# A change to a kernel

A Trainium2 kernel in raw Bass. Each change is traced through the code before it is run; then its result is given, and at the end why.

## The inputs

From the reference program:

~~~python
D_MODEL = 1024
BATCH = 1
SEQ = 512
DEPTH = 1
HEAD_DIM = 64
NA_HEADS = 8
NA_WIDTH = NA_HEADS * HEAD_DIM
NA_ROWS = 8
NA_COLS = 16
GRID_W = 64
DIL_PAIRS = ((128, 1), (512, 4), (2048, 16))
NB_GROUPS = len(DIL_PAIRS)
NB_HEADS_PER_GROUP = 4
NB_HEADS = NB_GROUPS * NB_HEADS_PER_GROUP
NB_WIDTH = NB_HEADS * HEAD_DIM
ALIBI_MAX_EXP = 8.0
LOCAL_QBLOCK = 64
D_FF = 2816
N_IN = 3 * NA_WIDTH + 3 * NB_WIDTH + 2 * D_MODEL
NORM_EPS = 1e-6
ATTN_SCALE = HEAD_DIM ** -0.5
DEPTH_2 = 2
CHUNK = 64
Q_BLOCK = 128
N_MIXERS = 4
GW = D_MODEL // N_MIXERS
HG = GW // HEAD_DIM
CG = GW // HG
DQ = HEAD_DIM // 2
RW_DECAY_RANK = 32
RW_A_RANK = 32
RW_GATE_RANK = 64
RW_GN_EPS = 64e-5
SG_CHUNK = 128
FFN_CONV = 3
ROPE_THETA = 10000.0
EPS = 1e-6
NEG_INF = -1e30
A_SIZES = [GW, GW, GW, RW_DECAY_RANK, RW_A_RANK, RW_GATE_RANK]
B_SIZES = [GW, GW, GW]
C_SIZES = [GW, GW]
D_SIZES = [GW, GW, GW, HG]
GROUP_COLS = [sum(A_SIZES), sum(B_SIZES), sum(C_SIZES), sum(D_SIZES)]
def setup_inputs(seed=0):
    out = dict(first_inputs(seed))
    for name, value in second_inputs(seed + 1).items():
        if name != "x":
            out[name + "_2"] = value
    return out
def setup_inputs(seed=0):
    import zlib
    import numpy as np
    out = dict(_drawn_inputs(seed))
    spreads = {}
    factors = {'ffn2_post_g': 3.532,
     'ada_b_2': 2.67,
     'norm1_g_2': 4.674,
     'norm2_g_2': 4.237,
     'rw_w0_2': 4.168,
     'rw_w_up_2': 4.879,
     'rw_a0_2': 8.0,
     'rw_k_k_2': 200.0,
     'rw_k_a_2': 8.0,
     'rw_ln_g_2': 64.0,
     'rw_ln_b_2': 200.0,
     'df_lam_q1_2': 43.882,
     'df_lam_k1_2': 42.815,
     'df_lam_q2_2': 8.0,
     'df_lam_k2_2': 64.0,
     'df_q_g_2': 8.0,
     'df_k_g_2': 8.0,
     'df_sub_g_2': 200.0,
     'sg_b_2': 23.163,
     'sg_ln_g_2': 35.69,
     'sg_ln_b_2': 64.0,
     'fx_q_g_2': 67.842,
     'fx_k_g_2': 65.933,
     'fx_f_b_2': 34.454,
     'ffn_conv_b_2': 22.806}
    for name, (base, spread) in spreads.items():
        noise = np.random.default_rng([zlib.crc32(name.encode()), seed]).standard_normal(out[name].shape)
        drawn = base * np.exp(spread * noise) if base else spread * noise
        out[name] = jnp.asarray(drawn.astype(out[name].dtype))
    for name, factor in factors.items():
        out[name] = (out[name] * factor).astype(out[name].dtype)
    return out
~~~

## The kernel

This version passes the check below. Parts that the changes do not touch are left out, as marked.

~~~python
from contextlib import ExitStack, contextmanager
import numpy as np
import concourse.bass as bass
from concourse import mybir
F32 = mybir.dt.float32
F32R = mybir.dt.float32r
ALU = mybir.AluOpType
ACT = mybir.ActivationFunctionType
AX = mybir.AxisListType
P = 128
T = 512
NT = T // P
D = 1024
KD = D // P
FF = 2816
KF = FF // P
HD = 64
EPS = 1e-6
NEG = -1e30
RAW = 4
HI = 4
LO = 2
PRIME = 64
AHEAD = 2
BT = 896
class Counts:
    def __init__(self, known):
        self.known, self.names, self.value = known, {}, {}
        self.scope, self.stream, self.now = "", "", 0
    def bind(self, sems):
        self.sems = sems
    def of(self, stream, i, name):
        return f"{stream}.{i}/{name}"
    def turn(self, stream, i):
        self.stream, self.now = stream, i
    @contextmanager
    def layer(self, l):
        self.scope = f"L{l}."
        yield l
        self.scope = ""
    def mark(self, sem, name):
        self.value[sem] = self.value.get(sem, PRIME) + 1
        self.names[self.scope + name] = (sem, self.value[sem])
        if self.stream:
            self.names[self.scope + self.of(self.stream, self.now, name)] = (sem, self.value[sem])
        return self.sems[sem], 1
    def done(self, name, back=0):
        if not self.known or back > self.now:
            return self.sems["pe"], PRIME
        full = self.scope + name
        if self.stream:
            turn = self.scope + self.of(self.stream, self.now - back, name)
            full = turn if turn in self.known else full
        sem, value = self.known[full if full in self.known else name]
        return self.sems[sem], value
    def mine(self, sem):
        return self.sems[sem], self.value.get(sem, PRIME)
def pack(w):
    a, b = w.shape
    return w.reshape(a // P, P, b // P, P).transpose(2, 1, 0, 3).reshape(b // P, P, a)
def by_time(x, n):
    return x[:, n * P:n * P + P]
def grid_order(x):
    return x.rearrange("p (r n c) -> p r n c", n=NT, c=16)
def block_order(x):
    return x.rearrange("p (n r c) -> p r n c", n=NT, c=16)
def by_class(x, n):
    return x.rearrange("p (i r) -> p r i", r=NT)[:, n, :]
def columns(v):
    return np.asarray(v).reshape(-1, P).T
class Stream:
    def __init__(self, name, first, passes, chunks, per_layer=0):
        self.name, self.first, self.passes, self.chunks = name, first, passes, chunks
        self.body, self.per_layer = len(chunks), per_layer
        assert passes == 1 or self.body % RAW == 0
        self.end = first + passes * self.body
    def number(self, i, j, layer):
        return i * self.body + (self.first + j) + (layer * self.per_layer if self.per_layer else 0)
    def turn(self, i, j, layer):
        return i * (self.body // RAW) + (self.first + j) // RAW + (
            layer * (self.per_layer // RAW) if self.per_layer else 0)
class Machine:
    def __init__(self, nc, ctx, m):
# ... lines 84 to 90 stand in the diff
        self.landed = [sem(f"weights_landed{s}") for s in range(RAW)]
        self.hi_made, self.lo_made = sem("weight_hi_made"), sem("weight_lo_made")
        self.chunk_done = sem("chunk_multiplied")
        self.const_landed = sem("constants_landed")
        self.x_landed, self.stored = [sem(f"x_landed{q}") for q in range(4)], sem("output_stored")
        self.c_landed = sem("c_landed")
# ... lines 97 to 112 stand in the diff
        self.top += -(-size // 32) * 32
        assert self.top <= self.nc.sbuf_usable_end, (name, self.top)
        return t
    def need(self, eng, *names):
        for name in names:
            eng.wait_ge(*self.m.done(name))
    def alias(self, name, shape, dt, offset):
        return self.nc.alloc_sbuf_tensor_at(name, shape, dt, offset=offset)
    def sp_stream(self, sp, s, arrays, layer=0, part=None, after=None, each=None, late=None):
        def one(i, j):
            arr, per, off, kt = s.chunks[j]
            slot = (s.first + j) % RAW
            sp.wait_ge(self.lo_made, s.number(i, j, layer) + (PRIME + 1 - RAW))
            index = i * per + off
            if s.per_layer:
                index = index + layer * (arrays[arr].shape[0] // 2)
            sp.dma_start(self.raw[slot][:, 0:kt * P], arrays[arr][index]).then_inc(self.landed[slot], 16)
            if after is not None and j == 3:
                after(i)
            if late is not None and j == 7:
                late(i)
            if each is not None and i == 0:
                each(j)
        if part is None:
            self.run(sp, s, one)
        elif part == "head":
            self.run(sp, s, one, 0, 1)
        else:
            self.run(sp, s, one, 1)
    def run(self, eng, s, one, first=0, after=None):
        for i in range(first, s.passes if after is None else after):
            self.m.turn(s.name, i)
            for j in range(s.body):
                one(i, j)
        self.m.turn("", 0)
    def act_hi(self, act, s, i, j, layer=0):
        slot = (s.first + j) % RAW
        act.wait_ge(self.landed[slot], s.turn(i, j, layer) * 16 + 16)
        act.wait_ge(self.chunk_done, s.number(i, j, layer) + (PRIME + 1 - HI))
        act.activation(self.whi[slot][:, :], self.raw[slot][:, :], ACT.Copy).then_inc(self.hi_made, 1)
    def pool_stream(self, pool, s, layer=0, part=None, head=0):
        def one(i, j):
            kt = s.chunks[j][3]
            slot, lo = (s.first + j) % RAW, (s.first + j) % LO
            pool.wait_ge(self.hi_made, s.number(i, j, layer) + (PRIME + 1))
            pool.wait_ge(self.chunk_done, s.number(i, j, layer) + (PRIME + 1 - LO))
            pool.tensor_tensor(self.wlo[lo][:, 0:kt * P], self.raw[slot][:, 0:kt * P],
                               self.whi[slot][:, 0:kt * P].bitcast(F32), ALU.subtract).then_inc(self.lo_made, 1)
        if part is not None:
            for j in part:
                one(0, j)
        else:
            for j in range(head, s.body):
                one(0, j)
            self.run(pool, s, one, 1)
    def chunk_ready(self, eng, s, i, j, layer=0):
        eng.wait_ge(self.chunk_done, s.number(i, j, layer) + (PRIME + 1))
    def pe_tile(self, pe, s, j, k, bank, hi, lo, first, last):
        wh, wl = self.whi[(s.first + j) % RAW], self.wlo[(s.first + j) % LO]
        b = slice(k * P, k * P + P)
        pe.matmul(bank[:, :], wh[:, b], hi[:, k, :], start=first, stop=False)
        pe.matmul(bank[:, :], wh[:, b], lo[:, k, :], start=False, stop=False)
        return pe.matmul(bank[:, :], wl[:, b], hi[:, k, :], start=False, stop=last)
    def pe_chunk(self, pe, s, i, j, bank, hi, lo, layer=0, first=True, last=True, tiles=None, order=None):
        order = range(s.chunks[j][3]) if order is None else order
        pe.wait_ge(self.lo_made, s.number(i, j, layer) + (PRIME + 1))
        for n, k in enumerate(order):
            if tiles is not None:
                for name in [tiles(k)] if isinstance(tiles(k), str) else tiles(k):
                    pe.wait_ge(*self.m.done(name))
            ins = self.pe_tile(pe, s, j, k, bank, hi, lo, first and n == 0, last and n == len(order) - 1)
        ins.then_inc(self.chunk_done, 1)
    def pe_two(self, pe, s, banks, hi, lo, layer, tiles, lag=3, sums=None):
        for k in range(KD + lag):
            if k < KD:
                if k == 0:
                    pe.wait_ge(self.lo_made, s.number(0, 0, layer) + (PRIME + 1))
                pe.wait_ge(*self.m.done(tiles(k)))
# ... lines 191 to 193 left out
            if sums is not None and k >= lag:
                self.square_sum_pe(pe, sums, self.first_squares, k - lag)
# ... lines 196 to 200 left out
    def rms_act(self, act, nm, src, ready, sq=None, landed=None):
        m, sq = self.m, self.sq if sq is None else sq
        for k in range(KD):
# ... lines 204 to 207 left out
            if k == 0:
                act.activation(self.tmp[2][:, 0:1], self.eps, ACT.Sqrt).then_inc(*m.mark("act", f"{nm}.table"))
            act.activation(sq[:, k, :], src[:, k, :], ACT.Square).then_inc(*m.mark("act", f"{nm}.sq{k}"))
        act.wait_ge(*m.done(f"{nm}.sum{KD - 1}"))
        act.activation(self.tmp[2][:, 0:P], self.bank[7][:, 0:P], ACT.Sqrt, bias=self.eps, scale=1.0 / D).then_inc(*m.mark("act", f"{nm}.std"))
    def rms_pe(self, pe, nm, sq=None):
# ... lines 214 to 236 left out
    def post_dve(self, dve, nm, gain, half, h=None, h_gain=None):
# ... lines 238 to 251 left out
    def bare_act(self, act, nm, ready, gain, landed=None, weights=None):
# ... lines 253 to 262 left out
    def bare_std_act(self, act, nm):
        m = self.m
        act.wait_ge(*m.done(f"{nm}.sum{KD - 1}"))
        act.activation(self.tmp[2][:, 0:P], self.bank[7][:, 0:P], ACT.Sqrt, bias=self.eps, scale=1.0 / D).then_inc(*m.mark("act", f"{nm}.std"))
# ... lines 267 to 270 left out
    def pre_dve(self, dve, nm, gain, source=lambda x: x, target=lambda x: x):
# ... lines 272 to 281 left out
    def pre_act(self, act, nm, source=lambda x: x, target=lambda x: x):
# ... lines 283 to 307 left out
class Unit:
    def __init__(self, queries, pieces, sums, chunks):
        self.queries, self.pieces, self.sums, self.chunks = queries, pieces, sums, chunks
        self.wide = pieces[-1].at + pieces[-1].wide
class PairAttention:
    def __init__(self, mc, nm, units, q, k, v, z, pt, turned, o_banks, evac, q_ready, v_ready, hi, lo, staged):
        self.mc, self.nm, self.units = mc, nm, units
# ... lines 315 to 323 left out
    def pe(self, pe):
        mc, m, nm, units = self.mc, self.mc.m, self.nm, self.units
# ... lines 326 to 350 left out
        def values(n):
# ... lines 352 to 365 left out
            for par in range(2):
                factor = mc.inv[:, 2 * (n % 4) + par:2 * (n % 4) + par + 1].to_broadcast([P, HD])
# ... lines 368 to 380 left out
        mc, m, nm = self.mc, self.mc.m, self.nm
# ... lines 382 to 393 left out
    def act(self, act):
        mc, m, nm = self.mc, self.mc.m, self.nm
        for n in self.steps(4):
            if n < self.count:
                w = self.units[n].wide
                for par in range(2):
# ... lines 400 to 402 left out
                    act.activation(z, z, ACT.Exp, bias=mc.negmax[:, s:s + 1], scale=-1.0,
                                   accum_out=mc.sums[:, s:s + 1]).then_inc(*m.mark("act", f"{nm}.e{n}.{par}"))
# ... lines 405 to 417 left out
    def dve(self, dve):
        mc, m, nm = self.mc, self.mc.m, self.nm
        def rows(n):
            u = self.units[n]
            for par in range(2):
# ... lines 423 to 425 left out
                for k, (first, last, table, scale) in enumerate(u.sums):
# ... lines 427 to 429 left out
                    low = mc.negmax if len(u.sums) == 1 else mc.lows
                    c = s if len(u.sums) == 1 else 2 * s + k
# ... lines 432 to 435 left out
                if len(u.sums) == 2:
                    dve.wait_ge(*m.mine("dve"))
                    dve.tensor_tensor(mc.negmax[:, s:s + 1], mc.lows[:, 2 * s:2 * s + 1], mc.lows[:, 2 * s + 1:2 * s + 2],
                                      ALU.min).then_inc(*m.mark("dve", f"{nm}.z{n}.{par}"))
        def invert(n):
# ... lines 441 to 443 left out
            dve.reciprocal(mc.inv[:, s:s + 2], mc.sums[:, s:s + 2]).then_inc(*m.mark("dve", f"{nm}.r{n}"))
# ... lines 445 to 453 left out
        mc, m, nm = self.mc, self.mc.m, self.nm
# ... lines 455 to 469 left out
class Project:
    def __init__(self, mc, stream, hi, lo, ready, put, order=lambda j, x: x, scale=lambda j: 1.0, blocks=False, tiles=None):
        self.tiles = tiles
        self.mc, self.s, self.hi, self.lo, self.ready, self.put = mc, stream, hi, lo, ready, put
        self.order, self.scale, self.blocks = order, scale, blocks
    def pe(self, pe, layer=0):
# ... lines 476 to 481 left out
        if s.passes == 1:
            if self.tiles is not None:
                self.mc.pe_two(pe, s, self.mc.bank, self.hi, self.lo, layer, self.tiles)
            for j in range(2 if self.tiles is not None else 0, s.body):
# ... lines 486 to 493 left out
        s, mc, m = self.s, self.mc, self.mc.m
# ... lines 495 to 519 left out
    def __init__(self, mc, stream, hi, lo, ready, v, groups, second=()):
        self.mc, self.s, self.hi, self.lo, self.ready, self.v, self.groups = mc, stream, hi, lo, ready, v, groups
        self.second = second
    def pe(self, pe, layer=0):
        s, mc, m = self.s, self.mc, self.mc.m
# ... lines 525 to 543 left out
        s, mc, m = self.s, self.mc, self.mc.m
# ... lines 545 to 576 left out
        s, mc, m, b = self.s, self.mc, self.mc.m, self.block
# ... lines 578 to 587 left out
        s, mc, m, b = self.s, self.mc, self.mc.m, self.block
# ... lines 589 to 598 left out
        self.mc, self.s, self.ready, self.block = mc, stream, ready, block
    def pe(self, pe, layer):
        s, mc, m = self.s, self.mc, self.mc.m
# ... lines 602 to 626 left out
        s, mc, m, v = self.s, self.mc, self.mc.m, self.block.v3
# ... lines 628 to 638 left out
        s, mc, m, v = self.s, self.mc, self.mc.m, self.block.v3
# ... lines 640 to 651 left out
        self.mc, self.nm, self.first, self.ready, self.ada = mc, nm, first, ready, ada
        self.begun = False
    def sp(self, sp, i):
        mc, m = self.mc, self.mc.m
# ... lines 656 to 662 left out
        mc, m = self.mc, self.mc.m
# ... lines 664 to 672 left out
class FeedForward:
    def __init__(self, mc, nm, first, ready, ada=(None, None), norm=None):
        self.mc, self.nm, self.ready, self.norm = mc, nm, ready, norm
# ... lines 676 to 683 left out
        self.mc.sp_stream(sp, self.up, arrays, after=lambda i: self.ada_up.sp(sp, i) if i else None, each=begin)
# ... lines 685 to 690 left out
        self.mc.sp_stream(sp, self.down, arrays, after=rows, late=late)
# ... lines 692 to 694 left out
    def pe(self, pe):
        mc, m, nm = self.mc, self.mc.m, self.nm
        tiles = lambda k: f"{self.ready}{k}"
        def up(i, j):
            pe.wait_ge(*m.done(f"{nm}.{'mul' if j % 2 else 'half'}{j // 2}", back=1))
            if i == 0 and j < 2:
                if j == 0:
                    mc.pe_two(pe, self.up, mc.bank, mc.hh, mc.hl, 0, tiles, sums=self.norm)
# ... lines 703 to 718 left out
        mc, m, nm = self.mc, self.mc.m, self.nm
# ... lines 720 to 740 left out
        mc, m, nm = self.mc, self.mc.m, self.nm
# ... lines 742 to 771 left out
class ConvFeedForward(FeedForward):
# ... lines 773 to 782 left out
    def pe(self, pe, layer):
        mc, m, nm = self.mc, self.mc.m, self.nm
        tiles = lambda k: f"{self.ready}{k}"
        def up(i, j):
            pe.wait_ge(*m.done(f"{nm}.tap0{j}", back=1))
            if i == 0 and j < 2:
                if j == 0:
                    mc.pe_two(pe, self.up, mc.bank, mc.hh, mc.hl, layer, tiles)
                return
            mc.pe_chunk(pe, self.up, i, j, mc.bank[j], mc.hh, mc.hl, layer)
        mc.run(pe, self.up, up)
        pe.wait_ge(*m.done(m.of(self.up.name, self.up.passes - 2, f"{nm}.alo1")))
        def down(i, j):
            o, part = divmod(j, 3)
            if part == 0:
                pe.wait_ge(*m.done(f"{nm}.f{o}", back=1))
            if part == 2:
                pe.wait_ge(*m.done(f"{nm}.alo1"))
            mc.pe_chunk(pe, self.down, i, j, mc.bank[o], mc.ah[:, part * 8:, :], mc.al[:, part * 8:, :],
                        layer, first=part == 0, last=part == 2)
        mc.run(pe, self.down, down)
    def act(self, act, layer):
        mc, m, nm = self.mc, self.mc.m, self.nm
        def up(i, j):
            q = j // 2
            mc.act_hi(act, self.up, i, j + AHEAD, layer)
            mc.chunk_ready(act, self.up, i, j, layer)
            act.wait_ge(*m.done(f"{nm}.mul{q}", back=1))
            act.wait_ge(*m.done(f"{nm}.silu{q}", back=1))
            act.activation(mc.tmp[j][:, :], mc.bank[j][:, :], ACT.Identity, scale=self.column("tap2", i * 4 + j), bias=self.column("conv_b", i * 4 + j)).then_inc(*m.mark("act", f"{nm}.tap2{j}"))
            if j % 2:
                act.wait_ge(*m.done(f"{nm}.tap0{j}"))
                act.wait_ge(*m.done(f"{nm}.mul{q}", back=1))
                act.activation(mc.tmp[4 + q][:, :], mc.tmp[j][:, :], ACT.Silu).then_inc(*m.mark("act", f"{nm}.silu{q}"))
                act.wait_ge(*m.done(f"{nm}.mul{q}"))
                act.activation(mc.ah[:, i * 2 + q, :], mc.tmp[6 + q][:, :], ACT.Copy).then_inc(*m.mark("act", f"{nm}.ahi{q}"))
        mc.run(act, self.up, up)
        def down(i, j):
            mc.act_hi(act, self.down, i, j + AHEAD, layer)
        mc.run(act, self.down, down)
    def dve(self, dve, layer):
        mc, m, nm = self.mc, self.mc.m, self.nm
        def up(i, j):
            q = j // 2
            t = mc.tmp[j]
            dve.wait_ge(*m.done(f"{nm}.tap2{j}"))
            for back in (1, 2):
                dve.scalar_tensor_tensor(t[:, back:T], mc.bank[j][:, 0:T - back], self.column(f"tap{2 - back}", i * 4 + j), t[:, back:T], ALU.mult, ALU.add).then_inc(*m.mark("dve", f"{nm}.tap{2 - back}{j}"))
                dve.wait_ge(*m.mine("dve"))
            if j % 2:
                dve.wait_ge(*m.done(f"{nm}.silu{q}"))
                dve.wait_ge(*m.done(f"{nm}.alo{q}", back=1))
                dve.tensor_tensor(mc.tmp[6 + q][:, :], mc.tmp[j - 1][:, :], mc.tmp[4 + q][:, :], ALU.mult).then_inc(*m.mark("dve", f"{nm}.mul{q}"))
                dve.wait_ge(*m.done(f"{nm}.ahi{q}"))
                dve.tensor_tensor(mc.al[:, i * 2 + q, :], mc.tmp[6 + q][:, :], mc.ah[:, i * 2 + q, :].bitcast(F32), ALU.subtract).then_inc(*m.mark("dve", f"{nm}.alo{q}"))
        mc.run(dve, self.up, up)
        def down(i, j):
            o, part = divmod(j, 3)
            if part == 2:
                mc.chunk_ready(dve, self.down, i, j, layer)
                xs = mc.x[:, i * 4 + o, :]
                dve.scalar_tensor_tensor(xs, mc.bank[o][:, :], self.gate(i * 4 + o), xs, ALU.mult, ALU.add).then_inc(*m.mark("dve", f"{nm}.f{o}"))
        mc.run(dve, self.down, down)
        dve.wait_ge(*m.mine("dve"))
LAYER_COLUMNS = [("norm1", 8), ("norm2", 8), ("ada_b", 48), ("mu", 7), ("w0", 2), ("a0", 2), ("k_k", 2),
                 ("k_a", 2), ("r_k", 2), ("ln_g", 2), ("ln_b", 2), ("df_k_g", 1), ("df_q_g", 1), ("sub_g", 1),
                 ("fx_k_g", 1), ("fx_q_g", 1), ("f_b", 1), ("fl_a", 1), ("fl_b", 1), ("tap0", 44), ("tap1", 44), ("tap2", 44),
                 ("conv_b", 44), ("gn_eps", 1), ("gn_none", 1), ("gn_top", 1), ("lam", 128), ("lambda_init", 1), ("one_minus_init", 1)]
LAYER_AT = {}
for _n, _w in LAYER_COLUMNS:
    LAYER_AT[_n] = sum(w for _, w in LAYER_COLUMNS[:len(LAYER_AT)])
LAYER_WIDTH = sum(w for _, w in LAYER_COLUMNS)
SHARED = [("causal", T), ("near", T), ("inv_strict16", 64), ("inv_strict16_t", 64), ("upper32", 64), ("upper64", 64),
          ("upper", 64), ("upper_eye", 64), ("eye2", 64), ("tril_t", P), ("sel32", 32), ("head_window", 38), ("exp32", P),
          ("exp64", P)]
CH = 64
class SecondBlock:
    def __init__(self, mc, ins, first, n_layer=2):
        self.mc, self.m, self.ins, self.n_layer = mc, mc.m, ins, n_layer
        nc = mc.nc
        area, size = mc.area, T * 4
        at = lambda nm, shape, tiles, dt=F32: mc.alias(nm, shape, dt, area + int(tiles * size))
        hat = lambda nm, shape, tiles, dt=F32: mc.alias(nm, shape, dt, mc.places["h_hi"] + int(tiles * size))
        self.pj = at("projected", [P, 18, T], 0)
        self.v3 = at("v3", [P, NT, 768], 18)
        base = 24
        self.A, self.KK, self.Ld, self.Lc = (at(n, [P, 2, T], base + 2 * k) for k, n in
                                             enumerate(("a_gate", "kk", "log_decay", "log_cum")))
        self.rw_slots(at, hat, lambda nm, shape, tiles: mc.alias(nm, shape, F32, mc.places["tmp0"] + tiles * size))
        self.squares = at("squares", [P, 8, T], 32)
        self.cos, self.sin = at("cos", [P, T], 22), at("sin", [P, T], 23)
        self.F = mc.sbuf("forget_sum", [P, T])
        self.pick = mc.alias("pick", [P, 4, P], F32R, mc.places["forget_sum"])
        self.FH = mc.alias("forget_hi", [P, T], F32R, mc.places["tmp6"])
        self.FR = at("forget_rows", [P, T], 17, F32R)
        self.rows = [at(f"rows{i}", [P, 2, 2, T], base + 2 + 4 * i) for i in range(3)]
        self.probs = [mc.alias(f"probs{i}_2", [P, 2, T], F32, mc.places[n]) for i, n in enumerate(("w_lo1", "tmp4"))]
        self.OF = at("fx_out", [P, 2, T], 4)
        self.OA = mc.alias("products_and_factors", [P, 2, 2 * P], F32, mc.places["tmp7"])
        self.DO = at("df_out", [P, 2, T], base + 14)
        self.units = [(kind, p, t) for kind in ("df", "fx") for p in range(2) for t in (range(NT) if p == 0 else reversed(range(NT)))]
        self.sgw = mc.alias("sg_weights", [P, 4, P], F32, mc.places["silu_c"])
        self.sgrow = mc.alias("sg_rows", [P, 2, 256], F32, mc.places["silu_c"] + T * 4)
        self.sgb = mc.sbuf("sg_bias", [P, 2, P])
        self.lora = mc.sbuf("lora", [P, 256])
        self.bn = mc.sbuf("bn", [P, NT, 8])
        self.lc = mc.sbuf("layer_columns", [P, LAYER_WIDTH])
        self.mod = mc.sbuf("mod", [P, 48])
        self.gain = mc.sbuf("gains", [P, 16])
        self.ka1 = mc.sbuf("one_minus_ka", [P, 2])
        self.lamc = mc.sbuf("lam", [P, 16])
        self.mu1 = mc.sbuf("one_minus_mu", [P, 8])
        self.wl = mc.sbuf("decay_of_chunk", [P, 16])
        width = sum(w for _, w in SHARED)
        start = 2 * KF * size - width * 4
        start -= start % 32
        assert start >= (base + 16) * size, start / size
        self.shared = mc.alias("shared", [P, width], F32, area + start)
        self.sh, o = {}, 0
        for n, w in SHARED:
            self.sh[n] = self.shared[:, o:o + w]
            o += w
        self.sh["sel64"] = self.sh["head_window"][:, 6:38]
        self.b64, self.rot = (mc.mats[:, k * P:k * P + P] for k in (4, 6))
        per = 100
        S_ = lambda nm, f, passes, chunks: Stream(nm, f, passes, chunks, per)
        self.s_a = S_("l.pa", first, 1, [("l_fm", 18, j, KD) for j in range(18)])
        self.s_c = S_("l.pc", self.s_a.end, 1, [("l_tm", 6, j, KD) for j in range(6)])
        self.s_o = S_("l.wo", self.s_c.end, 1, [("l_wo", 8, j, KD) for j in range(8)])
        pj, v3 = self.pj, self.v3
        self.p_a = LayerProject(mc, self.s_a, lambda k: f"l1.h{k}", self)
        self.p_c = LayerTokens(mc, self.s_c, self.p_a.done(), self)
        self.ff = ConvFeedForward(mc, "l.ff", self.s_o.end, "l2.h", per, self.col,
                                  lambda k: self.mod[:, bass.ds(k + 40, 1)])
        assert self.ff.end - first == per
    def col(self, name, k=0):
        a = LAYER_AT[name] + k
        return self.lc[:, a:a + 1] if isinstance(a, int) else self.lc[:, bass.ds(a, 1)]
    def pt_(self, j, rows=slice(0, P)):
        return self.pj[rows, j, :]
    def sp_columns(self, sp, l):
        m, mc, ins = self.m, self.mc, self.ins
        if l:
            for q in range(2):
                sp.wait_ge(*m.done(f"L0.l.ff.alo{q}"))
            sp.wait_ge(*m.done("L0.l.ff.ahi1"))
        for dst, src in ((self.lc[:, :], ins["l_columns"][l]), (self.lora[:, :], ins["l_lora"][l])):
            sp.dma_start(dst, src).then_inc(mc.layer_landed, 16)
    def sp_all(self, sp):
        m, mc, ins = self.m, self.mc, self.ins
        for l in range(self.n_layer):
            def constants(j):
                if j == 3:
                    for q in range(4):
                        sp.wait_ge(*m.done(f"L0.l.ff.f{q}" if l else f"ff2.f{q}"))
                    for dst, src in ((self.shared[:, :], ins["shared"]), (self.cos[:, :], ins["cos"]), (self.sin[:, :], ins["sin"]),
                                     (self.sgw[:, :, :], ins["l_sgw"][l]), (self.sgrow[:, :, :], ins["l_sgrow"][l]),
# ... lines 940 to 952 left out
        m, mc = self.m, self.mc
# ... lines 954 to 962 left out
    def dve_all(self, dve):
        m, mc, col, pj = self.m, self.mc, self.col, self.pj
        tt, ts, stt = dve.tensor_tensor, dve.tensor_scalar, dve.scalar_tensor_tensor
        MU, AD, SU = ALU.mult, ALU.add, ALU.subtract
        for l in range(self.n_layer):
          with m.layer(l):
            dve.wait_ge(mc.layer_landed, l * 32 + 32)
            tt(self.mod[:, :], mc.mod_all[:, l * 48:l * 48 + 48], self.lc[:, LAYER_AT["ada_b"]:LAYER_AT["ada_b"] + 48], AD).then_inc(*m.mark("dve", "vector"))
            dve.wait_ge(*m.mine("dve"))
            for b in range(2):
                sc = self.mod[:, 24 * b + 8:24 * b + 16]
# ... lines 974 to 984 left out
            la = LAYER_AT["lam"]
# ... lines 986 to 994 left out
            def wo(i, j):
                mc.chunk_ready(dve, self.s_o, i, j, l)
                xs = mc.x[:, j, :]
                stt(xs, mc.bank[j % 4][:, :], self.mod[:, j + 16:j + 17], xs, MU, AD).then_inc(*m.mark("dve", f"l.wo.out{j}"))
# ... lines 999 to 1003 left out
    def rw_slots(self, at, hat, own):
# ... lines 1005 to 1009 left out
        self.X, self.vt, self.bt, self.kt = hat("kk_and_bmv", wide, 0), hat("v_tok", two, 4), hat("b_tok", two, 6), hat("k_tok", two, 8)
        self.N, self.NT, self.TM = hat("mat_N", two, 10), hat("mat_NT", two, 12), hat("mat_TM", two, 14)
# ... lines 1012 to 1015 left out
        self.GH, self.PT, self.Q = hat("g_and_h", wide, 10), at("mat_PT", two, 34), at("mat_Q", two, 36)
        self.R1, self.DW, self.S = hat("r_new", two, 14), own("decay_diag", two, 2), own("states", two, 4)
        self.Y = at("y", two, base)
    def rw_prep_dve(self, dve, j, l):
        m, mc, col = self.m, self.mc, self.col
# ... lines 1021 to 1094 left out
    def rw_prep_act(self, act, j):
        m, mc, col, pj = self.m, self.mc, self.col, self.pj
# ... lines 1097 to 1118 left out
        elif j == 13:
            act.wait_ge(*m.done("dfp.sum"))
            act.wait_ge(*m.done("rw.kkn1"))
            act.activation(mc.tmp[6][:, :], mc.bank[6][:, :], ACT.Sqrt, bias=mc.eps).then_inc(*m.mark("act", "dfp.std"))
# ... lines 1123 to 1142 left out
    def rw_prep_pe(self, pe, j, l):
        m, mc, pj, lo = self.m, self.mc, self.pj, self.lora
        mm = lambda out, a, b: pe.matmul(out, a, b, start=True, stop=True)
        cols = lambda k: slice(k * P, k * P + P)
        if j == 8:
# ... lines 1148 to 1151 left out
            for k in range(2):
                x = mm(mc.bank[6 + k][:, :], lo[0:32, cols(k)], pj[0:32, 6, :])
            x.then_inc(*m.mark("pe", "rw.lora_w"))
        elif j == 10:
            for k in range(2):
                pe.wait_ge(*m.done(f"rw.kstd{k}"))
                x = mm(mc.bank[4 + k][:, :], lo[32:64, cols(k)], pj[32:64, 6, :])
# ... lines 1159 to 1175 left out
        m, mc, pj, lo = self.m, self.mc, self.pj, self.lora
# ... lines 1177 to 1195 left out
    def v_prep_act(self, act, j):
        m, mc, pj = self.m, self.mc, self.pj
        if j == 0:
# ... lines 1199 to 1202 left out
            act.activation(pj[:, 6, :], mc.bank[4][:, :], ACT.Sqrt, bias=mc.eps).then_inc(*m.mark("act", "fxp.std"))
# ... lines 1204 to 1209 left out
    def v_prep_dve(self, dve, j):
        m, mc, col = self.m, self.mc, self.col
# ... lines 1212 to 1251 left out
        elif j == 4:
# ... lines 1253 to 1275 left out
            stt(L(15), L(10), col("gn_none"), col("gn_eps"), MU, AD).then_inc(*m.mark("dve", "df.eps"))
    def rw_pe(self, pe):
        m, mc = self.m, self.mc
# ... lines 1279 to 1382 left out
    def rw_act(self, act):
        m, mc, col = self.m, self.mc, self.col
# ... lines 1385 to 1408 left out
        act.activation(self.bn[:, :, 0:1], self.bn[:, :, 7:8], ACT.Sqrt, bias=mc.eps).then_inc(*m.mark("act", "sg.std"))
# ... lines 1410 to 1427 left out
        m, mc = self.m, self.mc
# ... lines 1429 to 1456 left out
        m, mc, col = self.m, self.mc, self.col
# ... lines 1458 to 1529 left out
    def mix_pe(self, pe):
        m, mc, pj, U = self.m, self.mc, self.pj, self.units
# ... lines 1532 to 1557 left out
        def values(n):
# ... lines 1559 to 1566 left out
            for par in range(2):
                f = mc.lows[:, 8 + n % 4 * 2 + par:9 + n % 4 * 2 + par] if kind == "df" else mc.inv[:, n % 4 * 4 + par:n % 4 * 4 + par + 1]
# ... lines 1569 to 1612 left out
    def mix_act(self, act):
        m, mc, pj, U = self.m, self.mc, self.pj, self.units
        need = lambda *names: mc.need(act, *names)
        copy = lambda dst, src, name: act.activation(dst, src, ACT.Copy).then_inc(*m.mark("act", f"mx.{name}"))
        for n in range(20):
            if n < 16:
                kind, p, t = U[n]
                for r in range(4 if kind == "df" else 2):
# ... lines 1621 to 1623 left out
                    act.activation(z, z, ACT.Exp, bias=mc.negmax[:, s:s + 1], scale=-1.0,
                                   accum_out=mc.sums[:, s:s + 1]).then_inc(*m.mark("act", f"mx.e{n}.{r}"))
# ... lines 1626 to 1658 left out
    def mix_dve(self, dve):
        m, mc, col, pj, U = self.m, self.mc, self.col, self.pj, self.units
# ... lines 1661 to 1665 left out
        for n in range(19):
            if 2 <= n < 18 and U[n - 2][0] == "df":
# ... lines 1668 to 1670 left out
                for par in range(2):
                    z, r = self.rows[i % 3], i % 4 * 2 + par
                    stt(z[:, par, 0, 0:wd], z[:, par, 1, 0:wd], mc.lows[:, r:r + 1], z[:, par, 0, 0:wd], MU, AD).then_inc(*m.mark("dve", f"mx.w{i}.{par}"))
            if 1 <= n < 17:
# ... lines 1675 to 1677 left out
                dve.reciprocal(mc.inv[:, s:s + wide], mc.sums[:, s:s + wide]).then_inc(*m.mark("dve", f"mx.r{i}"))
                if wide == 4:
                    dve.wait_ge(*m.done(f"mx.r{i}"))
                    pairs = lambda x: x[:, s:s + 4].rearrange("p (a c) -> p c a", c=2)
                    stt(mc.lows[:, i % 4 * 2:i % 4 * 2 + 2], pairs(mc.sums)[:, 0, :], self.lamc[:, 3:4], pairs(mc.inv)[:, 1, :], MU, MU).then_inc(*m.mark("dve", f"mx.ratio{i}"))
            if n < 16:
# ... lines 1684 to 1687 left out
                for r in range(4 if kind == "df" else 2):
# ... lines 1689 to 1693 left out
                    dve.tensor_tensor_reduce(self.rows[n % 3][:, par, c, 0:wd], bank[:, 0:wd], table,
                                             -(HD // 2) ** -0.5 if kind == "df" else -HD ** -0.5, 3e38, AD, ALU.min,
                                             mc.negmax[:, s:s + 1]).then_inc(*m.mark("dve", f"mx.z{n}.{r}"))
# ... lines 1697 to 1734 left out
    def mix_pool(self, pool):
        m, mc, pj, U = self.m, self.mc, self.pj, self.units
        need = lambda *names: mc.need(pool, *names)
        def lo(k, src, hi, name):
            need(hi)
            pool.tensor_tensor(mc.hl[:, k, :], src, mc.hh[:, k, :].bitcast(F32), ALU.subtract).then_inc(*m.mark("pool", name))
        factor = lambda n: mc.lows[:, 8 + n % 4 * 2:10 + n % 4 * 2]
        pairs = lambda x, n: x[:, n % 4 * 4:n % 4 * 4 + 4].rearrange("p (a c) -> p c a", c=2)
        def out(n):
            kind, p, t = U[n]
            need(f"mx.oa{n}")
            o = (self.DO if kind == "df" else self.OF)[:, p, t * P:t * P + P]
            pool.tensor_tensor(o, self.OA[:, (n + 1) % 2, 0:P], self.OA[:, (n + 1) % 2, P:2 * P], ALU.mult).then_inc(*m.mark("pool", f"mx.o{n}"))
        def fine(n):
            _, p, t = U[n]
            need(f"mx.xhi{n}")
            q = slice(t * P, t * P + P)
            pool.tensor_tensor(mc.hl[:, 6 + p, q], self.OF[:, p, q], mc.hh[:, 6 + p, q].bitcast(F32), ALU.subtract).then_inc(*m.mark("pool", f"mx.xlo{p}"))
        for n in range(20):
            if n < 8:
                need(f"mx.r{n}", *([f"mx.v{n - 4}"] if n >= 4 else []))
                pool.tensor_scalar(factor(n), pairs(mc.inv, n)[:, 0, :], self.lamc[:, 8:9], None, ALU.mult).then_inc(*m.mark("pool", f"mx.f{n}"))
            if n in (5, 7):
                k = (n - 5) // 2
                need(f"mx.mixed{k}")
                pool.tensor_tensor(pj[:, 15 + k, :], pj[:, 15 + k, :], self.OF[:, k, :], ALU.mult).then_inc(*m.mark("pool", f"mx.sg{k}"))
            if 3 <= n < 19:
                out(n - 3)
            if n in (9, 10):
                lo(4 + n - 9, pj[:, 15 + n - 9, :], f"mx.shi{n - 9}", f"mx.slo{n - 9}")
            if n >= 12:
                fine(n - 4)
    def act_all(self, act):
        m, mc, col, pj = self.m, self.mc, self.col, self.pj
        for l in range(self.n_layer):
          with m.layer(l):
            before = (lambda k: "L0." + m.of("l.ff.down", k // 4, f"l.ff.f{k % 4}")) if l else (lambda k: f"p4.x{k}")
            mc.rms_act(act, "l1", mc.x, before)
            mc.shifted_act(act, "l1", lambda k: self.gain[:, k:k + 1], lambda k: self.mod[:, k:k + 1])
            act.wait_ge(*m.done("l.mu1"))
            self.p_a.act(act, l)
            self.p_c.act(act, l)
            self.rw_act(act)
            self.mix_act(act)
            def wo(i, j):
                mc.act_hi(act, self.s_o, i, j + AHEAD, l)
            mc.run(act, self.s_o, wo)
            mc.rms_act(act, "l2", mc.x, lambda k: f"l.wo.out{k}", self.squares)
            mc.shifted_act(act, "l2", lambda k: self.gain[:, 8 + k:9 + k], lambda k: self.mod[:, 24 + k:25 + k])
            self.ff.act(act, l)
    def pe_all(self, pe):
        m, mc, pj = self.m, self.mc, self.pj
        mm = lambda out, a, b, start=True, stop=True, **kw: pe.matmul(out, a, b, start=start, stop=stop, **kw)
        for l in range(self.n_layer):
          with m.layer(l):
            mc.rms_pe(pe, "l1")
            pe.wait_ge(mc.layer_landed, l * 32 + 32)
            self.p_a.pe(pe, l)
            self.p_c.pe(pe, l)
            self.rw_pe(pe)
            self.mix_pe(pe)
            mixed = [f"mx.{n}lo{k}" for n in "ydsx" for k in range(2)]
            def wo(i, j):
                if j >= 4:
                    pe.wait_ge(*m.done(f"l.wo.out{j - 4}"))
                mc.pe_chunk(pe, self.s_o, i, j, mc.bank[j % 4], mc.hh, mc.hl, l,
                            tiles=None if j else lambda k: mixed[k], order=(4, 5, 6, 0, 1, 2, 3, 7))
            mc.run(pe, self.s_o, wo)
            mc.rms_pe(pe, "l2", self.squares)
            self.ff.pe(pe, l)
PARTS = (1, 2)
def build(nc, ins, out, known):
    m = Counts(known)
    with ExitStack() as ctx:
        mc = Machine(nc, ctx, m)
        ncol = ins["columns"].shape[1]
        mc.cols = mc.sbuf("columns", [P, ncol])
        nmat = ins["matrices"].shape[1]
        mc.mats = mc.sbuf("matrices", [P, nmat])
        mc.ident, mc.ones = mc.mats[:, 0:P], mc.mats[:, P:2 * P]
        mc.eps = mc.cols[:, ncol - 1:ncol]
        mc.negmax, mc.sums, mc.inv = (mc.sbuf(n, [P, 32]) for n in ("negmax", "sums", "inv"))
        mc.lows = mc.sbuf("lows", [P, 16])
        mc.mod_all = mc.sbuf("mod_all", [P, 96])
        mc.silu_c, mc.ada_sum = mc.sbuf("silu_c", [P, D]), mc.sbuf("ada_sum", [P, 4])
        mc.layer_landed, mc.late_landed = (
            ctx.enter_context(nc.semaphore(n)) for n in ("layer_landed", "late_landed"))
        mc.ada_landed = [ctx.enter_context(nc.semaphore(f"ada_landed{k}")) for k in range(2)]
        mc.ada = [mc.alias(f"ada{k}", [P, D], F32, mc.places[f"tmp{4 + 2 * k}"]) for k in range(2)]
# ... lines 1824 to 1831 stand in the diff
            area = mc.area
        else:
            area = mc.top
        at = lambda nm, shape, dt, tiles: mc.alias(nm, shape, dt, area + int(tiles * tile_bytes))
        assert area + 2 * KF * tile_bytes <= nc.sbuf_usable_end, area
        mc.ah = at("hidden_hi", [P, KF, T], F32R, 0)
        mc.first_squares = at("first_squares", [P, KD, T], F32, 30)
        mc.factor = second.F if second is not None else mc.sbuf("factor", [P, T])
        mc.al = at("hidden_lo", [P, KF, T], F32R, KF)
        oah, oal = at("oa_hi", [P, 4, T], F32R, 0), at("oa_lo", [P, 4, T], F32R, 4)
        ka, qa, va = at("k_a", [P, 4, T], F32, 8), at("q_a", [P, 4, T], F32, 12), at("v_a", [P, NT, 512], F32, 16)
        table_a = at("table_a", [P, 8, 896], F32, 20)
        obl, obh = at("ob_lo", [P, 6, T], F32R, 8), at("ob_hi", [P, 6, T], F32R, 17)
        qb, kb, vb = at("q_b", [P, 6, T], F32, 11), at("k_b", [P, 6, T], F32, 20), at("v_b", [P, NT, 768], F32, 26)
        own = lambda nm, shape, tile: mc.alias(nm, shape, F32, mc.places["tmp0"] + int(tile * tile_bytes))
        z_a = [own(f"rows_a{s}", [P, 2, 384], 1.5 * s) for s in range(3)]
        pt_a = own("probs_a", [P, 2, 384], 4.5)
        z_b = [own("rows_b0", [P, 2, 768], 0), own("rows_b1", [P, 2, 768], 3), at("rows_b2", [P, 2, 768], F32, 36.25)]
        pt_b = at("probs_b", [P, 2, 768], F32, 39.25)
        table_b, table_c = at("table_b", [P, NT, T], F32, 32), own("table_c", [P, 4, 256], 6)
        mh, ml = at("merged_hi", [P, KD, T], F32R, 26), at("merged_lo", [P, KD, T], F32R, 34)
        col = lambda name, k: mc.cols[:, ins["where"][name] + k:ins["where"][name] + k + 1]
        passes = KF // 2
        up = passes * 4
        ada = [Modulation(mc, n, f, ready, ins["ada"]) for n, f, ready in (
            ("ada1.", -4, "n1.h7"), ("ada2.", up - 4, "ada1.3"), ("ada3.", up, "ada2.3"),
            ("ada4.", up + 4, "n3.h7"), ("ada5.", 2 * up + 4, "ada4.3"))]
        ff1 = FeedForward(mc, "ff1", 0, "n1.h", (ada[0], (ada[1], ada[2])), "n1")
        a_kq = Stream("a.kq", ff1.end, 1, [("w_akq", 8, j, KD) for j in range(8)])
        a_v = Stream("a.v", a_kq.end, 1, [("w_av", 4, j, KD) for j in range(4)])
        b_kq = Stream("b.kq", a_v.end, 1, [("w_bkq", 12, j, KD) for j in range(12)])
        b_v = Stream("b.v", b_kq.end, 1, [("w_bv", 6, j, KD) for j in range(6)])
        gates = Stream("gate", b_v.end, KD, [("w_ga", 1, 0, KD), ("w_gb", 1, 0, KD), ("w_ba", 1, 0, 4), ("w_bb", 1, 0, 6)])
        w_out = Stream("wo", gates.end, 1, [("w_out", 8, j, KD) for j in range(8)])
        ff2 = FeedForward(mc, "ff2", w_out.end, "n3.h", (ada[3], (ada[4],)), "n3")
        turn_by = lambda j: "dve" if j % 2 else "act"
        whole = slice(0, T)
        pa_kq = Project(mc, a_kq, mc.hh, mc.hl, [],
                        lambda i, j: ((qa if j // 4 else ka)[:, j % 4, :], turn_by(j)),
                        scale=lambda j: HD ** -0.5 if j // 4 else 1.0, tiles=lambda k: f"n2.h{k}")
        pa_v = ProjectTokens(mc, a_v, mc.hh, mc.hl, pa_kq.done(), va, [(4, 0, 4, 512, 0, by_time)])
        near = []
        for p in range(4):
            for t, (c0, c1, at_) in enumerate(((0, 2, 0), (0, 3, 256), (1, 4, 256), (2, 4, 640))):
                keys, w = slice(c0 * P, c1 * P), (c1 - c0) * P
                n = len(near)
                piece = Piece(p, keys, 0, w, [n % 2 * 2, n % 2 * 2 + 1], 0)
                rows = lambda par, p=p, at_=at_, w=w: table_a[:, 2 * p + par, at_:at_ + w]
                near.append(Unit(slice(t * P, t * P + P), [piece], [(0, 0, rows, (-1.0, -1.0))],
                                 [[(c - c0, c, p * P) for c in range(c0, c1)]]))
        def near_out(n, bank):
            p, t = divmod(n, NT)
            return by_time(oah[:, p, :], t), bank[:, 0:P]
        a_att = PairAttention(mc, "aatt", near, qa, ka, va, z_a, pt_a, lambda par, i: (4 + par, i * P), [6, 7],
                              [("pt0.", "act", 4, lambda w: pt_a[:, 0, 0:w], lambda b, w: b[:, 0:w], (0,)),
                               ("pt1.", "dve", 5, lambda w: pt_a[:, 1, 0:w], lambda b, w: b[:, 0:w], (1,))],
                              pa_kq.done(), pa_v.done(), near_out, lambda n: by_time(oal[:, n // NT, :], n % NT),
                              [at(f"staged_a{k}", [P, 2 * P], F32, 34 + k) for k in range(2)])
        slot = lambda j: (j // 2) + (j % 2) * 3
        pb_kq = Project(mc, b_kq, mc.hh, mc.hl, [],
                        lambda i, j: (kb[:, slot(j), :] if j < 2 else
                                      (qb if j // 6 else kb)[:, slot(j % 6), :].rearrange("p (r i) -> p r i", r=NT), turn_by(j)),
                        order=lambda j, x: x if j < 2 else x.rearrange("p (i r) -> p r i", r=NT),
                        scale=lambda j: 1.0 if j < 6 else col("q_scale", j % 2) if j < 8 else -HD ** -0.5)
        pb_v = ProjectTokens(mc, b_v, mc.hh, mc.hl, pb_kq.done(), vb,
                             [(0, 0, 4, 512, 0, by_class), (4, 4, 6, 256, 512, by_time)])
        far = []
        for pi in range(2):
            for r in range(NT):
                own_keys = slice(r * P, r * P + P)
                pieces = [Piece(3 * pi, whole, 0, T, [0, 2], 0), Piece(3 * pi + 1, own_keys, T, P, [1, 3], 0),
# ... lines 1903 to 1911 left out
        b_att = PairAttention(mc, "batt", far, qb, kb, vb, z_b, pt_b,
# ... lines 1913 to 1920 left out
                              [at("staged_b0", [P, T], F32, 42.25), mc.alias("staged_b1", [P, T], F32, mc.places["forget_sum"])])
# ... lines 1922 to 2046 left out
        def pe_first(pe):
# ... lines 2048 to 2064 left out
            def product(i, j):
# ... lines 2066 to 2069 left out
                mc.pe_chunk(pe, w_out, i, j, mc.bank[j % 4], mh, ml, tiles=None if j else lambda k: ["gate.lo"] if k == KD - 1 else [])
# ... lines 2071 to 2076 left out
        def _(sp):
            xt = ins["x"].rearrange("(k p) t -> p k t", p=P)
            sp.dma_start(mc.cols[:, :], ins["columns"]).then_inc(mc.const_landed, 16)
# ... lines 2080 to 2154 left out
def shared_constants():
    out = {}
    inv = 1.0 / (10000.0 ** (np.arange(0, 32, 2, dtype=np.float32) / 32))
    ang = np.arange(T, dtype=np.float32)[:, None] * inv[None, :].astype(np.float32)
# ... lines 2159 to 2176 left out
def pack_moving(w):
    n = w.shape[1]
    wide = lambda x, per: x.reshape(KD // per, per, P, x.shape[1]).transpose(0, 2, 1, 3).reshape(KD // per, P, D)
    return np.concatenate([wide(w[:, 0:512], 2)] + ([wide(w[:, 512:768], 4)] if n > 512 else []))
def layout_second(a, d):
# ... lines 2182 to 2213 left out
    for l in range(2):
        c = {"norm1": columns(b("norm1_g")[l]), "norm2": columns(b("norm2_g")[l]), "ada_b": columns(b("ada_b")[l]),
             "mu": columns(b("rw_mu")[l]), "w0": columns(b("rw_w0")[l]), "a0": columns(b("rw_a0")[l]),
             "k_k": columns(b("rw_k_k")[l]), "k_a": columns(b("rw_k_a")[l]),
             "r_k": columns(b("rw_r_k")[l].reshape(-1)), "ln_g": columns(b("rw_ln_g")[l]),
             "ln_b": columns(b("rw_ln_b")[l]), "df_k_g": np.tile(b("df_k_g")[l], 4)[:, None],
# ... lines 2220 to 2224 left out
        halves = lambda v: columns(v).reshape(P, 2, KF).transpose(0, 2, 1).reshape(P, 2 * KF)
# ... lines 2226 to 2232 left out
        lam = np.concatenate([b(f"df_lam_{x}")[l] for x in ("q1", "k1", "q2", "k2")])
        c["lam"] = np.broadcast_to(lam, (P, 128))
# ... lines 2235 to 2239 left out
def layout(a):
# ... lines 2241 to 2261 left out
    cols, where, at = [], {}, 0
    for n in ("ffn1_pre_g", "ffn1_post_g", "mix_pre_g", "mix_post_g", "ffn2_pre_g", "ffn2_post_g"):
        c = columns(np.asarray(a[n])[0])
        where[n], at = at, at + c.shape[1]
        cols.append(c)
    where["q_scale"], at = at, at + 2
    cols.append(np.repeat(-HD ** -0.5 * np.exp2(8.0 * (np.arange(4) + 1) / 12).reshape(2, 2).T, HD, axis=0))
    cols.append(np.full((P, 1), EPS, np.float32))
    d["columns"] = np.concatenate(cols, 1)
# ... lines 2271 to 2282 left out
def kernel(**inputs):
# ... lines 2284 to 2287 left out
    for _ in range(2):
        nc = bacc.Bacc("TRN2", target_bir_lowering=False, num_devices=1)
        ins = {n: nc.dram_tensor(f"in_{n}", v.shape, F32, kind="ExternalInput").ap() for n, v in arrays.items()}
# ... lines 2291 to 2296 left out
~~~

## The check

Each version is built for the chip and then run in the instruction-level simulator with its race detector on. The run must end, and the outputs must be finite and agree with the reference within bounds. A version can fail by a data race, a semaphore race, a deadlock, NaN or inf, wrong values, a read of memory that it has not written, or a refusal by the build. The simulator fills memory that was never written with NaN and refuses most reads of bytes that still belong to an earlier tile. The race detector takes semaphore waits and drains, with what follows from them, as order. Queue order serves between TensorE's matmuls and transposes, except in the row-tile case below; on another engine it does not order a compute instruction's write after an earlier compute instruction's read, whatever the distance. It also counts as data races, when nothing orders them, two engines on one PSUM bank and 32-partition quadrant, reads included; two matmuls from different row tiles of one tiling mode into one bank and quadrant; and two Pool instructions in which different Q7 cores both read or both write the same 16 partitions, the cores being counted from each operand's start partition. A wait on an engine's compute instruction covers its earlier compute instructions. Most reads of SBUF or PSUM bytes last written under another tensor's name are refused, padding included.

## Change 1, to the kernel above

~~~diff
--- before.py
+++ after.py
@@ -84,7 +84,7 @@
         self.nc, self.m = nc, m
         self.base = -(-nc.sbuf_base // 32) * 32
         self.top = self.base
-        self.places = {}
+        self.places, self.early = {}, {}
         self.ctx = ctx
         sem = lambda n: ctx.enter_context(nc.semaphore(n))
         self.sems = {n: sem(n + "_done") for n in ("pe", "act", "dve", "pool")}
@@ -97,16 +97,24 @@
         self.table_landed = [sem(f"table_landed{s}") for s in range(2)]
         m.bind(self.sems)
         self.bank = [ctx.enter_context(nc.psum_tensor(f"bank{b}", [P, 512], F32)) for b in range(8)]
+        self.place_early(("layer_columns", LAYER_WIDTH), ("mod", 48), ("gains", 16), ("one_minus_ka", 2))
         self.x = self.sbuf("x", [P, KD, T])
         self.hh = self.sbuf("h_hi", [P, KD, T], F32R)
+        self.place_early(("negmax", 32), ("sums", 32), ("inv", 32), ("lows", 16), ("lam", 16))
         self.hl = self.sbuf("h_lo", [P, KD, T], F32R)
         self.raw = [self.sbuf(f"raw{s}", [P, KD * P]) for s in range(RAW)]
         self.whi = [self.sbuf(f"w_hi{s}", [P, KD * P], F32R) for s in range(HI)]
         self.wlo = [self.sbuf(f"w_lo{s}", [P, KD * P], F32R) for s in range(LO)]
         self.tmp = [self.sbuf(f"tmp{s}", [P, T]) for s in range(8)]
+        assert all(self.places[n] % 64 == 0 for n in ("h_hi", "h_lo", "raw0", "w_hi0", "w_lo0", "tmp0"))
         self.f = self.alias("f", [P, KD, T], F32, self.places["h_lo"])
         self.sq = self.alias("h_squares", [P, KD, T], F32, self.places["h_hi"])
+    def place_early(self, *columns):
+        for name, n in columns:
+            self.early[name] = self.sbuf(name, [P, n])
     def sbuf(self, name, shape, dt=F32):
+        if name in self.early:
+            return self.early[name]
         size = int(np.prod(shape[1:])) * 4
         t = self.nc.alloc_sbuf_tensor_at(name, shape, dt, offset=self.top)
         self.places[name] = self.top
@@ -1824,8 +1832,8 @@
         tile_bytes = T * 4
         second = None
         if 2 in PARTS:
-            mc.area = mc.top + 4 * (T + 2 * P + 256 + 32 + LAYER_WIDTH + 48 + 16 + 2 + 16 + 8 + 16) + 32 * 12
-            mc.area -= mc.area % 32
+            mc.area = mc.top + 4 * (T + 2 * P + 256 + 32 + 8 + 16)
+            mc.area += -mc.area % 128 + 64
             second = SecondBlock(mc, ins, 206 if 1 in PARTS else 0)
             assert mc.top <= mc.area
             second.first_end = (206 if 1 in PARTS else 0) + 200
~~~

### Trace

1. The hunks in order.
- `self.places, self.early = {}, {}` adds a dictionary.
- `place_early` before `x` allocates layer_columns, mod, gains and one_minus_ka. A second call, between `h_hi` and `h_lo`, allocates negmax, sums, inv, lows and lam. An assertion asks for 64-byte alignment of six places.
- `sbuf` returns an early tensor when its name is already known.
- `mc.area` is computed from a shorter list and moved to 64 modulo 128.
- No semaphore, bank, shape or instruction changes. What changes is the SBUF address map.

2. Do the early shapes match the later requests? The later requests are `mc.sbuf("layer_columns", [P, LAYER_WIDTH])`, `("mod", [P, 48])`, `("gains", [P, 16])`, `("one_minus_ka", [P, 2])`, `("lam", [P, 16])`, `("lows", [P, 16])`, and `[P, 32]` for negmax, sums and inv. The early list has the same widths, all F32. Inside `place_early` the name is not yet in `self.early`, so the first call allocates and later calls return the same tensor. The names are used once each. `LAYER_WIDTH` is a module global that exists by the time Machine is constructed. This closes.

3. Alignment assertion. LAYER_WIDTH sums as 8+8+48+7 = 71, then seven pairs of 2 from w0 to ln_b give 85. Eight singles give 93, four times 44 give 269, three give 272, lam gives 400, and two give 402.
- layer_columns is 1608 bytes, padded to 1632. mod is 192, gains 64, one_minus_ka 8 padded to 32. The group is 1920 bytes, which is 30·64.
- x is 16384, so `h_hi` = base + 18304, which is 286·64 above base.
- The second group is 128+128+128+64+64 = 512 bytes, again a multiple of 64.
- raw, w_hi, w_lo and tmp are 4096 or 2048 bytes each.

All six places are therefore multiples of 64 exactly when base is. `self.base` is rounded to 32 only, and `nc.sbuf_base` is not printed, so this point rests on an unseen value; the offsets themselves are consistent.

4. Does the reserve in front of `mc.area` still hold what SecondBlock allocates? The remaining tensors are forget_sum 2048, sg_bias 1024, lora 1024, bn 128, one_minus_mu 32 and decay_of_chunk 64. Together they are 4320 bytes. The formula is 4·(512+256+256+32+8+16) = 4320, plus an alignment step of 64 to 191. `assert mc.top <= mc.area` holds.

5. Is the total larger? The old distance from the old top was 4·(1080+402+48+16+2+16) + 384 = 6640, less at most 31. The new one, counted from the same old top, is the moved 1632+192+64+32+64 = 1984, plus 4320, plus 64 to 191, that is 6368 to 6495. The area starts no later than before, so `area + 2 * KF * tile_bytes <= usable_end` still holds.

6. Which aliases run over more than one allocated tensor? These depend on adjacency, and adjacency is what changed.
- `own` at tmp0 spans up to tile 8: tmp0 to tmp7 are still contiguous.
- `probs1_2` uses tmp4 and tmp5, also contiguous. `probs0_2` is 4096 bytes in w_lo1, which is 4096.
- `f` is 16384 bytes at `h_lo` and `sq` is 16384 bytes at `h_hi`. Each stays inside its own tensor.
- sg_weights and sg_rows stay inside silu_c: 2048+2048 = 4096 bytes.

7. The remaining one is `hat = lambda nm, shape, tiles, dt=F32: mc.alias(nm, shape, dt, mc.places["h_hi"] + int(tiles * size))` with size 2048. `rw_slots` uses it as `hat("kk_and_bmv", wide, 0)`, `hat("v_tok", two, 4)`, `hat("b_tok", two, 6)`, `hat("k_tok", two, 8)`, mat_N at 10, mat_NT at 12 and mat_TM at 14. h_hi is only 8 tiles long, so tiles 8 to 15 were meant to be h_lo, directly behind it. With H for the address of h_hi, the old h_lo was at H + 16384, and k_tok began exactly there.

In the new map negmax is at H+16384, sums at H+16512, inv at H+16640, lows at H+16768 and lam at H+16832 to H+16896. h_lo begins at H+16896. k_tok still begins at H+8·2048 = H+16384. Its first 512 bytes in every partition are now exactly negmax, sums, inv, lows and lam.

8. Does any of these five carry a value across the life of k_tok? negmax, sums, inv and lows are written in mixing before being read there: `accum_out=mc.sums[...]`, the reduce into `mc.negmax`, `dve.reciprocal(mc.inv...)`, and the ratio into `mc.lows`. Their reads follow fresh writes. mix_pe's work stands behind rw_pe on the PE queue, and the negmax writer reads score banks made there, so those writes should lie behind the k_tok reads by PE.

lam differs. `self.lamc` is read in mixing by `stt(mc.lows[...], pairs(mc.sums)[:, 0, :], self.lamc[:, 3:4], ...)` on DVE and by `pool.tensor_scalar(factor(n), ..., self.lamc[:, 8:9], ...)` on Pool at n = 0. Nothing printed inside mix_dve or mix_pool writes those columns.

9. When is lam written? The block behind `la = LAYER_AT["lam"]` stands at the start of the layer in `dve_all`, and `v_prep_dve` at j == 4 still does `stt(L(15), L(10), ...)` marked df.eps. Both belong to the projection phases, though the lines defining L are left out. k_tok cannot be written until the last projection has read `mc.hl`, because mat_N, mat_NT, mat_TM and the rest of k_tok lie on it. Its writes therefore belong to the rw phase, after lam. `act_all` and `pe_all` both show the order p_a, p_c, rw, mix.

The first 128 words of k_tok, the token-ordered keys, are overwritten before mixing. The writes themselves are in left-out lines, but a two-tile tensor used for all tokens would hardly skip its first 128 columns.

10. What does the read at `mx.f0` meet? The bytes of lamc[:, 8:9] are at H+16832+32, last written under the name k_tok. That read is refused under the check's rule on names. Were it not refused, lambda would be key data and the values wrong. A race between a lam write and a k_tok write is conceivable, but the k_tok evacuation comes behind the projections and their DVE work.

11. Other neighbours: layer_columns now sits before x, and no printed alias starts in x or runs backwards. The shared table at `area + start` keeps its relative place. These close on the printed offsets.

12. Weighing: the overlap of k_tok with lam is certain from addresses and is met in layer 0, when mixing first reads lamc. An ordering race or a refused alignment assertion is less likely. The forecast is a refused read of bytes holding another tensor's data.

Verdict before the run: it reads memory that it has not written, or goes out of bounds (chance of passing: 5 in 100).

### Result

The version read memory that it had not written, or went out of bounds.

~~~text
RuntimeError: Attempt to read data for sbuf tensor lam_59 (id: 16) accessed memory that's potentially conflicting with
  - k_tok_103 (line 128, 
~~~

## Trying a fix

Step 10, with step 7's addresses, already found this fault: lam_59 is the tensor read and k_tok_103 the conflicting one; the message is cut after line 128. The repair sets h_lo directly behind h_hi again while lam and its four neighbours stay early.

~~~diff
--- before.py
+++ after.py
@@ -99,7 +99,7 @@
         self.bank = [ctx.enter_context(nc.psum_tensor(f"bank{b}", [P, 512], F32)) for b in range(8)]
         self.place_early(("layer_columns", LAYER_WIDTH), ("mod", 48), ("gains", 16), ("one_minus_ka", 2))
+        self.place_early(("negmax", 32), ("sums", 32), ("inv", 32), ("lows", 16), ("lam", 16))
         self.x = self.sbuf("x", [P, KD, T])
         self.hh = self.sbuf("h_hi", [P, KD, T], F32R)
-        self.place_early(("negmax", 32), ("sums", 32), ("inv", 32), ("lows", 16), ("lam", 16))
         self.hl = self.sbuf("h_lo", [P, KD, T], F32R)
         self.raw = [self.sbuf(f"raw{s}", [P, KD * P]) for s in range(RAW)]
~~~

The five tensors move before x, so k_tok at h_hi + 16384 starts on h_lo and the sixteen tiles of hat cover only h_hi and h_lo. The early bytes become 1920 + 512 = 2432, 38 times 64, so the alignment assertion keeps its answer; h_lo and all later places, with mc.area, stay put. A left-out alias that depends on another neighbour is the remaining, small risk. Chance of passing: 93 in 100.

The patched version passed the check.

The pass confirms that k_tok no longer meets lam's bytes and that the build's asserts hold; the patched version was not run on a chip. The patch cures the fault. It gives up the gap of 512 bytes between h_hi and h_lo, while all nine columns stay early. `hat` still relies on h_lo standing directly behind h_hi, and no printed assert guards that. The forecast's "only h_hi and h_lo" rests partly on the left-out lines of `rw_slots`.

## Why change 1 failed

The deciding rule is the check's: most reads of SBUF or PSUM bytes last written under another tensor's name are refused, this read of lam included. In the kernel before the change, h_lo stood directly behind h_hi, so k_tok fell on h_lo, and lam was allocated elsewhere. By the code's addresses a chip would be harmed too: mixing would use token data as lambda. That was not run.

The trace in hindsight. Step 7 decided it, and its addresses hold when recounted. Its words "The remaining one" are not exact: step 6 left out `mc.ada`, whose two tensors of 4096 bytes cover tmp4 to tmp7. Those places stay contiguous, so the forecast is not affected.

The result settles step 3's open doubt for the failing version, because the run got past the alignment assertion; the pass settles it for the patched version. The result also bears out step 9's inference that k_tok's writes come after lam's, which rested on left-out lines.

Step 8's claim that the other four columns are harmless rested on left-out PE lines. It stays untested as a whole, because the failing run stopped at the read of lam and the patched version moves those columns out of the gap together with lam. Step 10's choice of `mx.f0` as the first read is a guess that the message, as far as it is shown, neither confirms nor denies.

To carry over. When a change puts an allocation between two buffers, list every alias that starts in the first buffer or ahead of it and check whether any of them runs past the first buffer's end. Then check whether a value placed in the gap is still read after the alias is written, or the alias is still read after the gap is written.
